# A change to a kernel

A Trainium2 kernel in raw Bass. Each change is traced through the code before it is run; then its result is given, and at the end why.

## The inputs

From the reference program:

~~~python
D_MODEL = 1024
BATCH = 1
SEQ = 512
DEPTH = 1
DEC_BATCH = 8
DEC_SEQ = 4
PAST_LEN = 2048
PAGE_SIZE = 128
HEAD_DIM = 64
H_SB = 8
H_DIL = 8
D_SB = H_SB * HEAD_DIM
D_DIL = H_DIL * HEAD_DIM
DIL_CONFIGS = ((128, 1), (512, 4), (2048, 16))
DIL_SPAN = 128
WIN_MAX = 2048
Q_BLOCK = 128
ROPE_THETA = 10000.0
SB_BIAS_INIT = -6.0
PEER_HEADS = 8
PEER_NKEYS = 128
PEER_N = PEER_NKEYS * PEER_NKEYS
PEER_DKEY = 256
PEER_TOPK = 16
PEER_TOKEN_BLOCK = 256
DN_ALPHA = (2.0 * DEPTH) ** 0.25
DN_BETA = (8.0 * DEPTH) ** -0.25
LN_EPS = 1e-5
kernel_name = 'hybrid_stickbreak_dilated_peer_step'
_drawn_inputs = setup_inputs
def setup_inputs(seed: int = 0) -> dict:
    key = jax.random.key(seed)
    ks = jax.random.split(key, 20)
    n_pages = PAST_LEN // PAGE_SIZE
    n_used = DEC_BATCH * n_pages
    n_pool = n_used + n_used // 4
    page_table = jax.random.permutation(ks[0], n_pool)[:n_used].reshape(DEC_BATCH, n_pages).astype(jnp.int32)
    n_buf = min(WIN_MAX, PAST_LEN)
    d_in = 3 * D_SB + 3 * D_DIL
    col_scale = jnp.concatenate([jnp.ones((2 * D_SB,)), jnp.full((D_SB,), DN_BETA),
                                 jnp.ones((2 * D_DIL,)), jnp.full((D_DIL,), DN_BETA)])
    w_in = jax.random.normal(ks[1], (D_MODEL, d_in), jnp.float32) * (D_MODEL ** -0.5) * col_scale[None, :]
    w_out = jax.random.normal(ks[2], (D_SB + D_DIL, D_MODEL), jnp.float32) * ((D_SB + D_DIL) ** -0.5) * DN_BETA
    return {
        'x_prompt': jax.random.normal(ks[3], (BATCH, SEQ, D_MODEL), jnp.float32),
        'x_sample': jax.random.normal(ks[4], (DEC_BATCH, DEC_SEQ, D_MODEL), jnp.float32),
        'cache_k_sb': jax.random.normal(ks[5], (n_pool, PAGE_SIZE, H_SB, HEAD_DIM), jnp.float32),
        'cache_v_sb': jax.random.normal(ks[6], (n_pool, PAGE_SIZE, H_SB, HEAD_DIM), jnp.float32) * DN_BETA,
        'page_table': page_table,
        'state_k_win': jax.random.normal(ks[7], (DEC_BATCH, n_buf, H_DIL, HEAD_DIM), jnp.float32),
        'state_v_win': jax.random.normal(ks[8], (DEC_BATCH, n_buf, H_DIL, HEAD_DIM), jnp.float32) * DN_BETA,
        'w_in': w_in,
        'w_out': w_out,
        'sb_logit_bias': SB_BIAS_INIT + 0.1 * jax.random.normal(ks[17], (H_SB,), jnp.float32),
        'ln1_g': 1.0 + 0.02 * jax.random.normal(ks[9], (D_MODEL,), jnp.float32),
        'ln1_b': 0.02 * jax.random.normal(ks[10], (D_MODEL,), jnp.float32),
        'peer_wq': jax.random.normal(ks[11], (D_MODEL, PEER_HEADS * PEER_DKEY), jnp.float32) * (D_MODEL ** -0.5),
        'peer_subkeys': jax.random.normal(ks[12], (2, PEER_NKEYS, PEER_DKEY // 2), jnp.float32) * ((PEER_DKEY // 2) ** -0.5),
        'peer_u': jax.random.normal(ks[13], (PEER_N, D_MODEL), jnp.float32) * (D_MODEL ** -0.5),
        'peer_v': jax.random.normal(ks[14], (PEER_N, D_MODEL), jnp.float32) * DN_BETA,
        'ln2_g': 1.0 + 0.02 * jax.random.normal(ks[15], (D_MODEL,), jnp.float32),
        'ln2_b': 0.02 * jax.random.normal(ks[16], (D_MODEL,), jnp.float32),
    }
def setup_inputs(seed=0):
    import zlib
    import numpy as np
    out = dict(_drawn_inputs(seed))
    spreads = {}
    factors = {'sb_logit_bias': 8.0, 'ln2_g': 2.86, 'ln2_b': 2.857}
    for name, (base, spread) in spreads.items():
        noise = np.random.default_rng([zlib.crc32(name.encode()), seed]).standard_normal(out[name].shape)
        drawn = base * np.exp(spread * noise) if base else spread * noise
        out[name] = jnp.asarray(drawn.astype(out[name].dtype))
    for name, factor in factors.items():
        out[name] = (out[name] * factor).astype(out[name].dtype)
    return out
~~~

## The kernel

This version passes the check below. Parts that the changes do not touch are left out, as marked.

~~~python
from contextlib import ExitStack
import numpy as np
import concourse.bass as bass
from concourse import mybir
F32 = mybir.dt.float32
F32R = mybir.dt.float32r
BF16 = mybir.dt.bfloat16
I32 = mybir.dt.int32
U32 = mybir.dt.uint32
ALU = mybir.AluOpType
ACT = mybir.ActivationFunctionType
AX_X = mybir.AxisListType.X
P = 128
# ... lines 14 to 16 left out
DB, DT = 8, 4
NS = DB * DT
N = SEQ + NS
NT = 5
NP = NT * P
H, HD = 8, 64
DH = H * HD
NPAIR = H // 2
PAGES = 16
N_POOL = 160
# ... lines 27 to 38 left out
SCALE = HD ** -0.5
# ... lines 40 to 42 left out
LOWEST = -3.0e38
# ... lines 44 to 52 left out
NW = NEAR + FAR
K_SLOTS = 8
# ... lines 55 to 64 left out
def constants():
    r = np.arange(P)
    ident = np.eye(P, dtype=np.float32)
    tri = (r[:, None] >= r[None, :]).astype(np.float32)
# ... lines 69 to 74 left out
        for dil in DILS[1:]:
# ... lines 76 to 106 left out
class Steps:
    def __init__(self, eng, sem):
        self.eng, self.sem, self.base, self.n = eng, sem, 0, 0
# ... lines 110 to 112 left out
    def wait(self, back=0):
        self.eng.wait_ge(self.sem, self.base + (self.n - back))
    def link(self, ins):
        self.do(ins)
        self.wait()
# ... lines 118 to 123 left out
def build(nc, x_prompt, x_sample, cache_k_sb, cache_v_sb, page_table, state_k_win, state_v_win,
# ... lines 125 to 128 left out
    with ExitStack() as ctx:
        kept = ctx.enter_context(nc.sbuf_tensor("kept", [P, KEPT], F32))
        pages_sb = ctx.enter_context(nc.sbuf_tensor("pages_sb", [1, DB * PAGES], I32))
        psum = ctx.enter_context(nc.psum_tensor("psum", [P, 8 * BANK], F32))
        gates_dram = nc.dram_tensor("gates_dram", [NCHUNK, P, NK * CHUNK], F32).ap()
        gelu_dram = nc.dram_tensor("gelu_dram", [SETS, P, ND], F32).ap()
        made = {}
# ... lines 136 to 142 stand in the diff
                 "dotted": "x_high", "added": "x_low", "rows_gelu": "proj_ready", "rows_gated": "qk_ready",
                 "u_rows_in_0": "sample_apart", "u_rows_in_1": "sb_logits", "u_rows_in_2": "x_t_ready",
# ... lines 145 to 151 stand in the diff
                made[name] = ctx.enter_context(nc.semaphore(name))
            return made[name]
# ... lines 154 to 170 left out
        def bank(b, n=1):
            return psum[:, b * BANK:(b + n) * BANK]
        x_nat = take(NT * D).rearrange("p (t d) -> p t d", t=NT)
        sq = take(5 * P)
        ident, tri, ones, diag, iota = (sq[:, i * P:(i + 1) * P] for i in range(5))
# ... lines 176 to 180 left out
        v_n = {k: take(NT * DH).rearrange("p (t d) -> p t d", t=NT) for k in ("sb", "dil")}
        q_s = {k: take(H * NS).rearrange("p (h s) -> p h s", h=H) for k in ("sb", "dil")}
        k_s = {k: take(NPAIR * NS).rearrange("p (c s) -> p c s", c=NPAIR) for k in ("sb", "dil")}
# ... lines 184 to 191 left out
        over = sem("stage_over")
        WITHOUT_POOL = (1, 4)
        stage = {}
        def end_stage(eng):
            name = eng.engine
            stage[name] = stage.get(name, 0) + 1
            if eng is nc.gpsimd and stage[name] in WITHOUT_POOL:
                return
            eng.drain().then_inc(over, 1)
            eng.wait_ge(over, 5 * stage[name] - len([n for n in WITHOUT_POOL if n <= stage[name]]))
# ... lines 202 to 210 stand in the diff
        steps = {}
        def own_steps(eng, name):
            if name not in steps:
                steps[name] = Steps(eng, sem(f"{name}_step"))
# ... lines 215 to 226 left out
        GROUPS = ("q_sb", "k_sb", "q_dil", "k_dil", "v_sb", "v_dil")
# ... lines 228 to 235 left out
        def proj_out(c, half, t):
            kind = GROUPS[c].split("_")[1]
# ... lines 238 to 240 left out
        def _(sp):
            sp.dma_start(sq, square).then_inc(sem("square_in"), 16)
            for t in range(4):
                sp.dma_start(x_nat[:, t, :], x_rows[:, t, :]).then_inc(sem(X_IN[t]), 16)
            sp.wait_ge(sem("tail_cleared"), 1)
            sp.dma_start(x_nat[0:NS, 4, :], xs_rows).then_inc(sem("small_in"), 16)
            sp.dma_start(cos_sb, cosine).then_inc(sem("angles_in"), 16)
            sp.dma_start(sin_sb, sine).then_inc(sem("angles_in"), 16)
            sp.dma_start(pages_sb[:, :], page_table.rearrange("b j -> (b j)").rearrange("(o n) -> o n", o=1))\
              .then_inc(sem("pages_in"), 16)
            for g in range(NG_IN):
                for e in range(2):
                    if g >= 1:
                        sp.wait_ge(sem("w_low"), 2 * (g - 1) + e + 1)
                    sp.dma_start(w_sb[e], w_in_g[2 * COLUMN[GROUPS[g // 2]] + g % 2, e]).then_inc(sem(f"w_in_{e}"), 16)
# ... lines 256 to 296 left out
                    pe.wait_ge(sem("proj_copied"), 10 * c + 10)
# ... lines 298 to 316 left out
                            pe.wait_ge(sem("proj_copied"), u - 3)
# ... lines 318 to 330 left out
        def _(act):
# ... lines 332 to 347 left out
            def q_copy(c):
                kind = GROUPS[c].split("_")[1]
# ... lines 350 to 370 left out
                            .then_inc(sem("proj_copied"), 1)
# ... lines 372 to 375 left out
        def _(dve):
# ... lines 377 to 384 left out
            def qk_copy(c):
                kind = GROUPS[c].split("_")[1]
# ... lines 387 to 398 left out
                dve.wait_ge(sem("proj_copied"), 10 * c + 10)
# ... lines 400 to 445 left out
        for engine in programs:
# ... lines 447 to 460 left out
        bias = small[:, 0:8]
# ... lines 462 to 482 left out
        def _(sp):
            sp.dma_start(bias, sb_logit_bias.rearrange("(o h) -> o h", o=1).to_broadcast([P, H]))\
              .then_inc(sem("counts_in"), 16)
            sp.dma_start(counts, count_prompt.rearrange("p (t k) -> p t k", t=4)).then_inc(sem("counts_in"), 16)
            window(sp, 0, 0, kw_first, "kw_in")
        @part("pool")
        def _(pool):
            pool.wait_ge(sem("counts_in"), 2 * 16)
            for n in range(MOVED):
                move_state(pool, n)
            pool.wait_ge(sem("v_sb_out"), 2 * 16)
            pool.wait_ge(sem("v_dil_out"), (1 + DB) * 16)
# ... lines 495 to 515 left out
                last.then_inc(sem("sb_out"), 1)
# ... lines 517 to 536 left out
        def _(act):
# ... lines 538 to 547 left out
                act.wait_ge(sem("sb_out"), h + 1)
# ... lines 549 to 552 left out
            for h in range(H):
# ... lines 554 to 556 left out
                act.activation(sb_z[h % 3], sb_z[h % 3], ACT.Exp).then_inc(sem("sb_weights"), 1)
# ... lines 558 to 561 left out
        def _(dve):
            dve.wait_ge(sem("counts_in"), 2 * 16)
            def logits(h):
                dve.wait_ge(sem("sb_scores"), h + 1)
                if h >= 3:
                    dve.wait_ge(sem("sb_out"), h - 2)
# ... lines 568 to 578 left out
            for h in range(H):
                if h + 1 < H:
                    logits(h + 1)
                dve.wait_ge(sem("sb_sums"), h + 1)
                dve.tensor_tensor(sb_z[h % 3], sb_z[h % 3], bank(3, 3)[:, 0:WIDE], ALU.subtract)\
# ... lines 584 to 589 stand in the diff
        dl_max, dl_neg, dl_sum, dl_inv = ([small[:, 64 + 16 * i + 4 * e:68 + 16 * i + 4 * e] for e in range(2)]
                                          for i in range(4))
        assert place[0] <= WORK + 6 * WIDE
        @part("pe")
        def _(pe):
            def scores(h):
                if h >= 1:
                    pe.wait_ge(sem("dl_logits"), 4 * h)
                else:
                    pe.wait_ge(sem("sb_logits"), H)
                    pe.wait_ge(sem("sb_exponents"), H)
# ... lines 601 to 604 left out
            def weigh(h):
# ... lines 606 to 614 left out
                last.then_inc(sem("dl_out"), 1)
# ... lines 616 to 631 left out
        def _(act):
            def exps(h):
                act.wait_ge(sem("dl_neg"), h + 1)
                for qb in range(KB):
                    a = PT_AT[qb] * P
                    x = dl_p[h % 2][:, a:a + (qb + 1) * P]
                    act.activation(x, x, ACT.Exp, bias=dl_neg[h % 2][:, qb:qb + 1],
                                   accum_out=dl_sum[h % 2][:, qb:qb + 1]).then_inc(sem("dl_exp"), 1)
            exps(0)
            for h in range(H):
                if h + 1 < H:
                    exps(h + 1)
                act.wait_ge(sem("dl_turn"), h + 1)
                if h >= 2:
                    act.wait_ge(sem("dl_out"), h - 1)
                act.activation(dl_t[h % 2], bank(4, 3)[:, 0:WIDE], ACT.Copy).then_inc(sem("dl_turned"), 1)
        @part("dve")
        def _(dve):
            dve.wait_ge(sem("counts_in"), 2 * 16)
            def logits(h):
# ... lines 652 to 655 left out
                    dve.wait_ge(sem("sb_out"), H - 1 + h)
                for qb in range(KB):
                    a, w = PT_AT[qb] * P, (qb + 1) * P
                    dve.tensor_tensor_reduce(out=dl_p[h % 2][:, a:a + w], in0=bank(qb)[:, 0:w], in1=counts[:, qb, 0:w],
                                             scale=SCALE, scalar=LOWEST, op0=ALU.add, op1=ALU.max,
                                             accum_out=dl_max[h % 2][:, qb:qb + 1]).then_inc(sem("dl_logits"), 1)
                dve.wait_ge(sem("dl_logits"), 4 * h + 4)
                dve.tensor_scalar(dl_neg[h % 2], dl_max[h % 2], -1.0, None, ALU.mult).then_inc(sem("dl_neg"), 1)
            def scale(h):
                dve.wait_ge(sem("dl_inverse"), h + 1)
                dve.wait_ge(sem("dl_out"), h + 1)
# ... lines 667 to 671 left out
            for h in range(H):
# ... lines 673 to 677 left out
                dve.reciprocal(dl_inv[h % 2], dl_sum[h % 2]).then_inc(sem("dl_inverse"), 1)
# ... lines 679 to 682 left out
        def _(pe):
            pe.wait_ge(sem("dl_out_scaled"), H)
            for t in range(4):
                for half in range(2):
                    u = 2 * t + half
                    if u >= 4:
                        pe.wait_ge(sem("o_t_copied"), u - 3)
                    for c in range(4):
                        last = pe.transpose(bank(u % 4)[:, c * P:(c + 1) * P],
                                            o_nat[:, t, (4 * half + c) * P:(4 * half + c + 1) * P], ident)
                    last.then_inc(sem("o_t_ready"), 1)
        @part("act")
        def _(act):
            act.wait_ge(sem("k_dil_out"), (1 + DB) * 16)
            for u in range(8):
                t, half = u // 2, u % 2
                act.wait_ge(sem("o_t_ready"), u + 1)
                act.activation(o_t[:, 4 * half:4 * half + 4, t * P:(t + 1) * P],
# ... lines 701 to 707 stand in the diff
        def to_rows(a):
            return a.rearrange("(o d) -> o d", o=1).to_broadcast([P, D])
        def norm_first(dve, st, x, g, count, r=P):
            for half in range(2):
                st.do(dve.bn_stats(stats[0:r, half, :], x[:, half * 512:(half + 1) * 512]))
            st.wait()
# ... lines 714 to 716 left out
        def norm_second(dve, st, x, b, count, r=P):
            dve.wait_ge(sem("deviation"), count)
            st.link(dve.reciprocal(inverse[0:r], deviation[0:r]))
            dve.scalar_tensor_tensor(x, x, inverse[0:r], b[0:r], ALU.mult, ALU.add).then_inc(sem("normed"), 1)
        def layer_norm(dve, st, x, g, b, count, r=P):
            norm_first(dve, st, x, g, count, r)
            norm_second(dve, st, x, b, count, r)
        HT = H * DT
        SW = PAGES * HT
# ... lines 726 to 737 stand in the diff
        ss_z = take(SW + HT)
        new_z, new_p = (take(DB * HT) for _ in range(2))
        new_e = ss_e[:, 0:DB * HT]
        QUAD = 4
        QUADS = PAGES // QUAD
        k_turned = [take(QUAD * DH).rearrange("p (c n) -> p c n", c=NPAIR) for _ in range(2)]
        q_page = take(HT)
        quad_rows = take(QUAD * P)
        page_logits = take(SW)
        mask_sb = page_logits[:, 0:DB * HT]
# ... lines 748 to 752 left out
        dw_rows = take(P)
        window_sb = take(WK)
        fresh_sb = take(DB * NS)
# ... lines 756 to 758 left out
        wo_sb = wo_tensor[:, :].rearrange("p (k n) -> p k n", k=KD)
        kw = work_era.enter_context(nc.sbuf_tensor("state_keys", [P, NW * DH], F32))[:, :].rearrange("p (m c) -> p m c", m=NW)
# ... lines 761 to 768 stand in the diff
        def pair_rows(pair):
            return slice(pair * 32, pair * 32 + PH_ROWS)
        def pair_heads(pair):
# ... lines 772 to 777 stand in the diff
        def more(b):
            return not (isinstance(b, int) and b >= DB - 1)
# ... lines 780 to 783 left out
        def _(sp):
            sp.dma_start(mask_sb[0:NS, :], mask_new).then_inc(sem("masks_in"), 16)
            sp.dma_start(window_sb, count_window).then_inc(sem("masks_in"), 16)
            sp.dma_start(fresh_sb, count_fresh).then_inc(sem("masks_in"), 16)
            for to, frm in ((row_g1, ln1_g), (row_b1, ln1_b)):
                sp.dma_start(to, to_rows(frm)).then_inc(sem("norms_in"), 16)
            def window_keys(b):
                sp.wait_ge(sem("kw_turned"), b + 1)
                window(sp, b, 0, kw, "kw_in")
            def window_values(b):
                sp.wait_ge(sem("dw_out"), b + 1)
# ... lines 795 to 804 stand in the diff
                        keys(b, K_SLOTS + s)
                    if s >= PAGES - K_SLOTS and pages and not (isinstance(b, int) and b == DB - 1):
                        keys(b + 1, s - (PAGES - K_SLOTS))
                    if s == 1 and more(b):
                        window_keys(b + 1)
                    if s == ROWS_AT and more(b):
# ... lines 811 to 825 stand in the diff
            pe.drain().then_inc(sem("quad_scored"), 2)
            pe.drain().then_inc(sem("quad_turned"), 1)
            pe.drain().then_inc(sem("values_used"), V_SLOTS)
            pe.drain().then_inc(sem("seq_out"), 1)
# ... lines 830 to 843 stand in the diff
                for pair in range(NPAIR):
                    last = pe.transpose(bank(j % 2)[:, pair * P:(pair + 1) * P],
                                        k_page[j % K_SLOTS][:, pair * P:(pair + 1) * P], ident)
# ... lines 847 to 861 left out
            def sums(b):
# ... lines 863 to 865 left out
                pe.matmul(bank(4), lhsT=ones, rhs=ss_c[:, HT:SW + HT], start=False, stop=True).then_inc(sem("seq_sums"), 1)
            def weigh(b, j):
# ... lines 868 to 873 left out
                for pair in range(NPAIR):
                    last = pe.matmul(bank(5)[pair_rows(pair), 0:P], lhsT=z_pages[:, j, pair_heads(pair)],
                                     rhs=v[:, pair_dims(pair)], start=(j == 0), stop=(j == PAGES))
                last.then_inc(sem("values_used" if j < PAGES else "seq_out"), 1)
            def turn_out(b):
                pe.wait_ge(sem("seq_rows"), b + 2)
                pe.wait_ge(sem("seq_stored"), 2 * b + 1)
                pe.wait_ge(sem("dw_stored"), 2 * min(b + 2, DB) + 1)
                pe.transpose(bank(4)[:, 0:P], pv_rows, ident).then_inc(sem("seq_turned"), 1)
# ... lines 883 to 893 stand in the diff
                    if 2 <= b <= 5:
# ... lines 895 to 906 left out
            def turn_weights(b):
                pe.wait_ge(sem("dw_scaled"), b + 1)
                for m in range(NW + 1):
                    w = P if m < NW else NS
                    last = pe.transpose(bank(6, 2)[0:w, m * P:(m + 1) * P], dw_p[:, m * P:m * P + w], ident)
                last.then_inc(sem("dw_turn"), 1)
# ... lines 913 to 919 stand in the diff
                        last = pe.matmul(bank(3)[pair_rows(pair), 0:P], lhsT=dw_t[:, m, pair_heads(pair)],
                                         rhs=v[:, pair_dims(pair)], start=(m == 0), stop=(m == NW))
# ... lines 922 to 936 stand in the diff
                    pe.wait_ge(sem("dw_turned"), t + 3)
# ... lines 938 to 942 left out
            def turn(b, pages, before):
                for s in range(PAGES):
                    if pages:
# ... lines 946 to 950 left out
                        if s == 0:
# ... lines 952 to 957 stand in the diff
                            weigh_window(b, ((0, 1, 2), (3, 4, 5), (6, 7))[s - OUT_W_AT])
# ... lines 959 to 979 left out
        def _(pool):
            def values(b, j):
                g = PAGES * b + j
                page = pool.value_load(pages_sb[0:1, g:g + 1], min_val=0, max_val=N_POOL - 1)
# ... lines 984 to 986 left out
            pool.wait_ge(sem("pages_in"), 16)
            for b in range(DB + 1):
                if b < DB:
# ... lines 990 to 993 left out
                    pool.tensor_copy(q_page.rearrange("p (h t) -> p h t", h=H), q_s["sb"][:, :, b * DT:(b + 1) * DT])\
# ... lines 995 to 998 left out
        @part("act")
# ... lines 1000 to 1009 stand in the diff
                if m < NW - 1:
# ... lines 1011 to 1022 stand in the diff
                act.activation(deviation, mean_var[:, 1:2], ACT.Sqrt, bias=eps).then_inc(sem("deviation"), 1)
            def quad_copy(b, g):
                act.wait_ge(sem("quad_scored"), QUADS * b + g + 3)
                act.wait_ge(sem("quad_turned"), QUADS * b + g + 1)
                act.activation(quad_rows, bank(2), ACT.Copy).then_inc(sem("quad_copied"), 1)
            def turn(b, pages, before):
                for s in range(PAGES):
                    if pages:
                        if s % QUAD == 0:
                            act.wait_ge(sem("quad_scored"), QUADS * b + s // QUAD + 1)
                        act.wait_ge(sem("page_turned"), PAGES * b + s + 1 + K_SLOTS)
                        act.activation(k_turned[s // QUAD % 2][:, :, s % QUAD * P:(s % QUAD + 1) * P], bank(s % 2).rearrange("p (c n) -> p c n", c=NPAIR), ACT.Copy)\
# ... lines 1035 to 1040 stand in the diff
                        if s >= KEYS_AT and (s - KEYS_AT) % 2 == 0 and more(b):
                            key_copy(b + 1, s - KEYS_AT)
# ... lines 1043 to 1046 left out
                    if s == 0:
# ... lines 1048 to 1050 left out
                        act.activation(ss_e, ss_e, ACT.Ln, bias=1.0).then_inc(sem("seq_log"), 1)
                    if s == EXP_AT:
                        act.wait_ge(sem("seq_exponents"), b)
                        act.activation(ss_z[:, 0:SW], ss_z[:, 0:SW], ACT.Exp).then_inc(sem("weights_ready"), 1)
# ... lines 1055 to 1058 left out
        def _(dve):
            st = own_steps(dve, "dve")
            dve.memset(eps, EPS).then_inc(sem("eps_set"), 1)
            dve.memset(bank(5)[:, 0:P], 0.0).then_inc(sem("banks_cleared"), 1)
            dve.memset(bank(6, 2), 0.0).then_inc(sem("banks_cleared"), 1)
            dve.memset(bank(2), 0.0).then_inc(sem("banks_cleared"), 1)
            st.link(dve.tensor_copy(bias_ht, bias.rearrange("p (h o) -> p h o", o=1).to_broadcast([P, H, DT])))
            st.do(dve.memset(new_z, 0.0))
            st.do(dve.memset(new_p, 0.0))
            flat_bias = small[:, 8:40]
# ... lines 1069 to 1084 stand in the diff
            dve.drain().then_inc(sem("seq_stored"), 1)
            dve.drain().then_inc(sem("dw_turned"), 1)
            dve.drain().then_inc(sem("dw_stored"), 1)
            dve.drain().then_inc(sem("dw_rows"), 1)
            def window_logits(b):
# ... lines 1090 to 1092 left out
                dve.tensor_tensor_reduce(out=dw_p[:, 0:WK], in0=bank(6, 2)[:, 0:WK], in1=window_sb,
                                         scale=SCALE, scalar=LOWEST, op0=ALU.add, op1=ALU.max, accum_out=dw_max)\
                    .then_inc(sem("dw_logits"), 1)
                st.wait()
# ... lines 1097 to 1101 left out
                dve.tensor_scalar(dw_top, dw_top, -1.0, None, ALU.mult).then_inc(sem("dw_top"), 1)
            def normalise(b):
# ... lines 1104 to 1106 left out
                dve.tensor_scalar(dw_p, dw_p, dw_inv, None, ALU.mult).then_inc(sem("dw_scaled"), 1)
# ... lines 1108 to 1111 left out
            def window_rows(b):
                dve.wait_ge(sem("dw_out"), b + 2)
                dve.tensor_copy(dw_rows, bank(3)[:, 0:P]).then_inc(sem("dw_rows"), 1)
            def window_store(b):
                dve.wait_ge(sem("dw_rows_turned"), b + 1)
                out = bank(4)[:, 0:P].rearrange("p (c n) -> p c n", c=NPAIR)
                for e in range(2):
                    r = slice(64 * e, 64 * e + 64)
                    dve.tensor_scalar(o_t[r, 4:8, bass.ds(b * DT + SEQ, DT)], out[r, :, e * DT:(e + 1) * DT],
                                      1.0, None, ALU.mult).then_inc(sem("dw_stored"), 1)
            def keep_quad(b, g):
# ... lines 1123 to 1125 left out
                dve.tensor_copy(page_logits[:, g * QUAD * HT:(g + 1) * QUAD * HT].rearrange("p (j c n) -> p j c n", j=QUAD, c=NPAIR),
                                bank(2).rearrange("p (j c n) -> p j c n", j=QUAD, c=NPAIR)[:, :, :, 0:PH_ROWS])\
# ... lines 1128 to 1133 stand in the diff
                                         ALU.mult, ALU.add).then_inc(sem("seq_logits"), 1)
                dve.tensor_scalar(ss_z[:, SW:SW + HT], by_b(new_z)[:, bass.ds(b, 1), :].rearrange("p o n -> p (o n)"),
# ... lines 1136 to 1149 stand in the diff
                    .then_inc(sem("residual"), 1)
            def window_step(b, s):
# ... lines 1152 to 1160 left out
                    window_store(b)
                if s > KEYS_AT and (s - KEYS_AT) % 2 == 1 and more(b):
# ... lines 1163 to 1168 stand in the diff
                        page_step(b, s)
                    if pages and s not in (TOP_AT, NORM_AT, KEYS_AT):
# ... lines 1171 to 1182 left out
            def page_step(b, s):
                if True:
                    if s == 0:
# ... lines 1186 to 1192 left out
                        for step in (2, 4, 8, 16):
                            w = SW + HT - step * HT
                            ins = dve.tensor_tensor(ss_c[:, 0:w], ss_c[:, 0:w], ss_c[:, step * HT:SW + HT], ALU.add)
# ... lines 1196 to 1202 left out
            def close(b, pages, before):
# ... lines 1204 to 1209 left out
                if before:
                    dve.wait_ge(sem("seq_turned"), b)
                    out = bank(4)[:, 0:P].rearrange("p (c n) -> p c n", c=NPAIR)
                    for e in range(2):
                        r = slice(64 * e, 64 * e + 64)
                        dve.tensor_scalar(o_t[r, 0:4, bass.ds((b - 1) * DT + SEQ, DT)], out[r, :, e * DT:(e + 1) * DT],
                                          1.0, None, ALU.mult).then_inc(sem("seq_stored"), 1)
            over_sequences(turn)
        for engine in programs:
# ... lines 1219 to 1233 left out
        def _(sp):
            for to, frm in ((row_g, ln1_g), (row_b, ln1_b)):
                sp.dma_start(to, to_rows(frm)).then_inc(sem("norms_in"), 16)
# ... lines 1237 to 1242 stand in the diff
                for piece in range(PIECES):
                    move_state(pool, n, piece, PIECES)
        @part("pe")
        def _(pe):
            def turn(t):
                pe.wait_ge(sem("normed"), t + 1)
                for half in range(2):
                    u = 2 * t + half
                    if u >= 4:
                        pe.wait_ge(sem("h1_low"), u - 3)
                    for k in range(4):
                        last = pe.transpose(bank(4 + u % 4)[:, k * P:(k + 1) * P],
                                            x_nat[:, t, (4 * half + k) * P:(4 * half + k + 1) * P], ident)
                    last.then_inc(sem("h1_t_ready"), 1)
            for k in range(KD):
                for j in range(4):
                    last = pe.matmul(bank(0)[j * NS:(j + 1) * NS, 0:D // 4], lhsT=o_t[:, k, SEQ:N],
                                     rhs=wo_sb[:, k, j * (D // 4):(j + 1) * (D // 4)], start=(k == 0), stop=(k == KD - 1))
            last.then_inc(sem("mixed"), 1)
            for t in range(NT):
                turn(t)
        @part("act")
        def _(act):
            for t in range(NT):
                if t == 1:
                    act.wait_ge(sem("variance"), NT)
                    act.activation(deviation[0:NS], mean_var[0:NS, 1:2], ACT.Sqrt, bias=eps[0:NS]).then_inc(sem("deviation"), 1)
                for half in range(2):
                    u = 2 * t + half
                    act.wait_ge(sem("h1_t_ready"), u + 1)
                    if t < NTD:
                        act.activation(h1_f[:, 4 * half:4 * half + 4, t * P:(t + 1) * P],
                                       bank(4 + u % 4).rearrange("p (k n) -> p k n", k=4), ACT.Copy)
                    act.activation(h1_tile(0, slice(4 * half, 4 * half + 4), t),
                                   bank(4 + u % 4).rearrange("p (k n) -> p k n", k=4), ACT.Copy).then_inc(sem("h1_high"), 1)
# ... lines 1278 to 1300 left out
        for engine in programs:
# ... lines 1302 to 1326 left out
        def top16(dve, st, values, rest, out, index, n, chunk=None):
# ... lines 1328 to 1350 left out
        def _(sp):
            for g in range(2, NWQ):
                sp.wait_ge(sem("w_low"), 2 * NG_IN + g - 1)
                sp.dma_start(wq_sb[g % 2], wq_g[g]).then_inc(sem(f"w_in_{g % 2}"), 16)
# ... lines 1355 to 1545 left out
            def turn(t):
                pass
# ... lines 1548 to 1567 left out
        def _(pool):
            pool.wait_ge(sem("ijg_ready"), NT)
            for p in range(2):
                pool.indirect_dma_start(out=first_rows[p], out_offset=None, in_=peer_u,
                                        in_offset=bass.IndirectOffsetOnAxis(ap=idx_t[:, p:p + 1], axis=0))\
                    .then_inc(sem(f"u_rows_in_{p}"), 16)
# ... lines 1574 to 1606 left out
            def turn(t):
                pe.wait_ge(sem("ijg_ready"), t + 3)
                if t >= 2:
                    pe.wait_ge(sem("table_copied"), 4 * TILE_CHUNKS * (t - 1) + 3)
                for x in range(3):
                    last = pe.transpose(bank(0)[:, x * P:(x + 1) * P], ijg[:, x, :], ident)
                last.then_inc(sem("ijg_turn"), 1)
# ... lines 1614 to 1685 left out
            def turn(t):
                act.wait_ge(sem("ijg_turn"), t + 1)
                act.activation(ijg_t[:, :, t * P:(t + 1) * P], bank(0)[:, 0:3 * P].rearrange("p (x n) -> p x n", x=3), ACT.Copy)\
                    .then_inc(sem("ijg_turned"), 1)
# ... lines 1690 to 1905 left out
        def _(dve):
# ... lines 1907 to 1944 left out
            def add(q, p):
# ... lines 1946 to 2001 left out
        def _(act):
            for i, t in enumerate(LAST_ORDER):
                r = rows_of(t)
                act.wait_ge(sem("variance"), NT + i + 1)
                act.activation(deviation[0:r], mean_var[0:r, 1:2], ACT.Sqrt, bias=eps[0:r]).then_inc(sem("deviation"), 1)
        @part("dve")
        def _(dve):
            st = own_steps(dve, "dve")
            dve.wait_ge(sem("norms_in"), 6 * 16)
            dve.wait_ge(sem("added"), PLACES * SETS)
            for i, t in enumerate(LAST_ORDER):
                r = rows_of(t)
                if t == NT - 1:
                    dve.wait_ge(sem("f_turned"), 1)
                if t < NTD:
                    dve.wait_ge(sem("y_tile"), t + 1)
                f = y_t if t == NTD else bank(2 * t if t < NTD else 6, 2)[0:r]
                dve.scalar_tensor_tensor(x_nat[0:r, t, :], x_nat[0:r, t, :], ALPHA, f, ALU.mult, ALU.add).then_inc(sem("residual"), 1)
                dve.wait_ge(sem("residual"), NT + 3 + i + 1)
                layer_norm(dve, st, x_nat[0:r, t, :], row_g2, row_b2, NT + i + 1, r)
        @part("sp")
        def _(sp):
            for i, t in enumerate(LAST_ORDER):
                sp.wait_ge(sem("normed"), NT + i + 1)
                to = y_rows[t] if t < 4 else y_sample.rearrange("b t d -> (b t) d")
                sp.dma_start(to, x_nat[0:rows_of(t), t, :]).then_inc(sem("y_out"), 16)
        @part("sp")
        def _(sp):
            sp.wait_ge(sem("y_out"), NT * 16)
            sp.wait_ge(sem("window_moved"), (MOVED + (2 * DB - MOVED) * PIECES) * 16)
# ... lines 2032 to 2036 left out
        def _(eng):
            run(programs["sp"], eng)
        @block.tensor
        def _(eng):
            run(programs["pe"], eng)
        @block.scalar
        def _(eng):
            run(programs["act"], eng)
        @block.vector
        def _(eng):
            run(programs["dve"], eng)
        @block.gpsimd
        def _(eng):
            run(programs["pool"], eng)
# ... lines 2051 to 2055 left out
def kernel(**inputs):
# ... lines 2057 to 2063 left out
    for name, a in given.items():
        arrays[f"in_{name}_dram"] = a
        args.append(nc.dram_tensor(f"in_{name}_dram", a.shape, mybir.dt.from_np(a.dtype), kind="ExternalInput").ap())
    for i, shape in enumerate(_OUTS):
        args.append(nc.dram_tensor(f"out_{i}_dram", shape, F32, kind="ExternalOutput").ap())
# ... lines 2069 to 2071 left out
~~~

## The check

Each version is built for the chip and then run in the instruction-level simulator with its race detector on. The run must end, and the outputs must be finite and agree with the reference within bounds. A version can fail by a data race, a semaphore race, a deadlock, NaN or inf, wrong values, a read of memory that it has not written, or a refusal by the build. The simulator fills memory that was never written with NaN and refuses most reads of bytes that still belong to an earlier tile.

## Change 1, to the kernel above

~~~diff
--- before.py
+++ after.py
@@ -136,7 +136,6 @@
         AGAIN = {"early_in_0": "dl_out_scaled", "early_in_1": "dl_scores", "early_turned": "dl_turn",
                  "early_copied": "dl_turned", "early_hidden": "o_t_copied", "early_gelu": "o_t_ready",
                  "early_out_0": "x_prompt_in", "early_out_1": "counts_in",
-                 "dw_rows": "dl_neg", "dw_rows_turned": "dl_inverse", "vw_in": "dl_out",
                  "sample_scores": "tail_cleared", "sample_rows_in": "square_in",
                  "pick_made": "proj_copied", "best_less": "sb_scores", "gate_exp": "sb_weights",
                  "ijg_ready": "qk_copied_dve", "ijg_turn": "q_copied_act", "ijg_turned": "staged_cleared",
@@ -145,7 +144,7 @@
                  "u_rows_in_3": "angles_in", "u_rows_in_4": "roped", "v_rows_in_0": "sb_exponents",
                  "v_rows_in_1": "sb_log", "v_rows_in_2": "sb_out", "v_rows_in_3": "sb_out_copied",
                  "v_rows_in_4": "sb_softplus", "gates_in_0": "sb_sums", "gates_in_1": "dl_exp"}
-        ON_FROM = {"kw_in": ("x_in_1", 16)}
+        ON_FROM = {"kw_in": ("x_in_1", 16), "vw_in": ("x_in_2", 16), "dw_rows": ("x_in_3", 16)}
         def sem(name):
             name = AGAIN.get(name, ON_FROM.get(name, (name, 0))[0])
             if name not in made:
@@ -202,9 +201,6 @@
         def clear_semaphores(sp):
             for name in AGAIN.values():
                 sp.sem_clear(sem(name))
-            sp.drain().then_inc(sem("cleared"), 1)
-        def await_cleared(eng):
-            eng.wait_ge(sem("cleared"), 1)
         programs = {"sp": [], "pe": [], "act": [], "dve": [], "pool": []}
         def part(engine):
             return programs[engine].append
@@ -584,6 +580,21 @@
                     .then_inc(sem("sb_exponents"), 1)
                 if h + 1 < H:
                     softplus(h + 1)
+        k_page = [v_n[kind][:, t, :] for kind in ("sb", "dil") for t in range(K_SLOTS // 2)]
+        cache_k = cache_k_sb.rearrange("g p h d -> g p (h d)")
+        def key_page(sp, g):
+            page = sp.value_load(pages_sb[0:1, g:g + 1], min_val=0, max_val=N_POOL - 1)
+            sp.dma_start(k_page[g % K_SLOTS], cache_k[bass.ds(page, 1)].rearrange("o p c -> (o p) c"))\
+                .then_inc(sem(f"k_page_{g % K_SLOTS}"), 16)
+        @part("sp")
+        def _(sp):
+            sp.wait_ge(sem("pages_in"), 16)
+            sp.wait_ge(sem("sb_out"), H)
+            for j in range(K_SLOTS // 2):
+                key_page(sp, j)
+            sp.wait_ge(sem("dl_out"), H)
+            for j in range(K_SLOTS // 2, K_SLOTS):
+                key_page(sp, j)
         PT_AT = (0, 1, 3, 6)
         dl_p = [take(WIDE, WORK)] + [take(WIDE)]
         dl_t = [take(WIDE) for _ in range(2)]
@@ -701,7 +712,6 @@
                                bank(u % 4).rearrange("p (c n) -> p c n", c=4), ACT.Copy).then_inc(sem("o_t_copied"), 1)
         for engine in programs:
             programs[engine].append(end_stage)
-            programs[engine].append(clear_semaphores if engine == "sp" else await_cleared)
         stats = small[:, 64:76].rearrange("p (g s) -> p g s", g=2)
         mean_var, deviation, inverse = small[:, 80:82], small[:, 84:85], small[:, 88:89]
         eps = small[:, 92:93]
@@ -726,12 +736,12 @@
         SUMS_AT, EXP_AT, PV_AT = 4, 5, 6
         TOP_AT, EXP_W_AT, NORM_AT, TURN_W_AT, OUT_W_AT = 2, 3, 4, 5, 6
         KEYS_AT, ROWS_AT, STORE_AT = 9, 10, 11
+        NEW_LOG_AT, NEW_SOFTPLUS_AT, NEW_SUMS_AT, NEW_EXP_AT, NEW_WEIGHTS_AT = 1, 3, 4, 6, 7
         WK = NW * P
         V_SLOTS = 8
         PH_ROWS = 2 * DT
         work_era.close()
         take_in(work_era, "sample", ALL_COLUMNS - SAMPLE - KD * D - NW * DH)
-        k_page = [v_n[kind][:, t, :] for kind in ("sb", "dil") for t in range(K_SLOTS // 2)]
         v_page = [take(DH) for _ in range(V_SLOTS)]
         ss_e = take(SW)
         ss_p, ss_c = take(SW + HT), take(SW + HT)
@@ -761,8 +771,8 @@
         kw_t = take(NW * DH).rearrange("p (c n) -> p c n", c=NPAIR)
         row_g1, row_b1 = take(D), take(D)
         MIX_AT, NORM_1_AT, DEVIATION_AT, NORM_2_AT = 7, 11, 12, 13
+        new_bank = bank(5)[:, P:P + DB * HT]
         z_pages = ss_z.rearrange("p (j n) -> p j n", j=PAGES + 1)
-        cache_k = cache_k_sb.rearrange("g p h d -> g p (h d)")
         cache_v = cache_v_sb.rearrange("g p h d -> g p (h d)")
         def by_b(a):
             return a.rearrange("p (b n) -> p b n", b=DB)
@@ -772,6 +782,8 @@
             return slice(pair * PH_ROWS, (pair + 1) * PH_ROWS)
         def pair_dims(pair):
             return slice(pair * P, (pair + 1) * P)
+        def key_bank(b, m):
+            return bank(3 + m % 2 if b == 0 else 3)
         def over_sequences(turn):
             for b in range(DB + 1):
                 turn(b, b < DB, b >= 1)
@@ -795,10 +807,8 @@
                 window(sp, b, 1, vw, "vw_in")
             def keys(b, j):
                 g = PAGES * b + j
-                page = sp.value_load(pages_sb[0:1, bass.ds(g, 1)], min_val=0, max_val=N_POOL - 1)
                 sp.wait_ge(sem("page_turned"), g + 1)
-                sp.dma_start(k_page[j % K_SLOTS], cache_k[bass.ds(page, 1)].rearrange("o p c -> (o p) c"))\
-                    .then_inc(sem(f"k_page_{j % K_SLOTS}"), 16)
+                key_page(sp, g)
             def turn(b, pages):
                 for s in range(PAGES):
                     if s < PAGES - K_SLOTS and pages:
@@ -811,15 +821,9 @@
                         window_values(b + 1)
                     if isinstance(b, int) and b == 0 and s < KD:
                         sp.dma_start(wo_sb[:, s, :], w_out[s * P:(s + 1) * P, :]).then_inc(sem("w_out_in"), 16)
-            sp.wait_ge(sem("pages_in"), 16)
-            for j in range(K_SLOTS):
-                keys(0, j)
             window_values(0)
-            turn(0, True)
-            with sp.Fori(0, DB - 2) as i:
-                turn(i + 1, True)
-            turn(DB - 1, True)
-            turn(DB, False)
+            for b in range(DB + 1):
+                turn(b, b < DB)
         @part("pe")
         def _(pe):
             pe.drain().then_inc(sem("page_turned"), K_SLOTS)
@@ -830,14 +834,6 @@
             pe.drain().then_inc(sem("kw_turned"), 1)
             pe.drain().then_inc(sem("dw_out"), 1)
             pe.drain().then_inc(sem("dw_scores"), 1)
-            pe.wait_ge(sem("banks_cleared"), 3)
-            out = by_b(bank(6)[0:NS, 0:DB * HT])
-            for pair in range(NPAIR):
-                last = pe.matmul(out[:, :, pair * 8:(pair + 1) * 8].rearrange("p b (e t) -> p b e t", e=2),
-                                 lhsT=k_s["sb"][:, pair, :],
-                                 rhs=q_s["sb"][:, 2 * pair:2 * pair + 2, :].rearrange("p e (b t) -> p b e t", t=DT),
-                                 start=True, stop=True)
-            last.then_inc(sem("new_scores"), 1)
             def turn_page(b, j):
                 pe.wait_ge(sem(f"k_page_{j % K_SLOTS}"), 32 * b + 16 * (j // K_SLOTS) + 16)
                 pe.wait_ge(sem("page_copied"), PAGES * b + j + 1)
@@ -883,11 +879,13 @@
             def turn_keys(b, m):
                 if m == 0:
                     pe.wait_ge(sem("kw_in"), ON_FROM["kw_in"][1] + 64 * b + 64)
-                    pe.wait_ge(sem("dw_rows"), b + 1)
-                else:
+                    pe.wait_ge(sem("dw_rows"), ON_FROM["dw_rows"][1] + b + 1)
+                elif b == 0 and m >= 2:
+                    pe.wait_ge(sem(f"kw_copied_{m % 2}"), m // 2)
+                elif b >= 1:
                     pe.wait_ge(sem(f"kw_copied_{(m - 1) % 2}"), (4 - (m - 1) % 2) * b + (m - 1) // 2 + 1)
                 for pair in range(NPAIR):
-                    last = pe.transpose(bank(3)[:, pair * P:(pair + 1) * P], kw[:, m, pair * P:(pair + 1) * P], ident)
+                    last = pe.transpose(key_bank(b, m)[:, pair * P:(pair + 1) * P], kw[:, m, pair * P:(pair + 1) * P], ident)
                 last.then_inc(sem("kw_turned" if m == NW - 1 else "kw_turn"), 1)
             def window_scores(b, ranges):
                 if ranges[0][0] == 0:
@@ -913,7 +911,7 @@
             def weigh_window(b, ms):
                 if ms[0] == 0:
                     pe.wait_ge(sem("dw_turned"), b + 2)
-                    pe.wait_ge(sem("vw_in"), 64 * b + 64)
+                    pe.wait_ge(sem("vw_in"), ON_FROM["vw_in"][1] + 64 * b + 64)
                 for m in ms:
                     v = vw[:, m, :] if m < NW else v_n["dil"][:, 4, :]
                     for pair in range(NPAIR):
@@ -922,15 +920,23 @@
                 if ms[-1] == NW:
                     last.then_inc(sem("dw_out"), 1)
             def turn_rows(b):
-                pe.wait_ge(sem("dw_rows"), b + 2)
+                pe.wait_ge(sem("dw_rows"), ON_FROM["dw_rows"][1] + b + 2)
                 if not (isinstance(b, int) and b == 0):
                     pe.wait_ge(sem("seq_exponents"), b)
                 pe.transpose(bank(4)[:, 0:P], dw_rows, ident).then_inc(sem("dw_rows_turned"), 1)
             for m in range(NW):
                 turn_keys(0, m)
-            pe.wait_ge(sem("new_softplus"), 1)
-            pe.matmul(bank(7)[:, 0:DB * HT], lhsT=tri, rhs=new_p, start=True, stop=True).then_inc(sem("new_sums"), 1)
-            pe.wait_ge(sem("new_exponents"), 1)
+            out = by_b(new_bank[0:NS, :])
+            for pair in range(NPAIR):
+                last = pe.matmul(out[:, :, pair * 8:(pair + 1) * 8].rearrange("p b (e t) -> p b e t", e=2),
+                                 lhsT=k_s["sb"][:, pair, :],
+                                 rhs=q_s["sb"][:, 2 * pair:2 * pair + 2, :].rearrange("p e (b t) -> p b e t", t=DT),
+                                 start=True, stop=True)
+            last.then_inc(sem("new_scores"), 1)
+            pe.wait_ge(sem("banks_cleared"), 3)
+            def new_sums():
+                pe.wait_ge(sem("new_softplus"), 1)
+                pe.matmul(new_bank, lhsT=tri, rhs=new_p, start=True, stop=True).then_inc(sem("new_sums"), 1)
             def mix(t, k):
                 if k == 0:
                     pe.wait_ge(sem("w_out_in"), KD * 16)
@@ -952,6 +958,8 @@
                             window_scores(b, ((0, BANK),))
                         if s == 1:
                             window_scores(b, ((BANK, WK - BANK), (WK, NS)))
+                        if b == 0 and s == NEW_SUMS_AT:
+                            new_sums()
                         if s == TURN_W_AT:
                             turn_weights(b)
                         if OUT_W_AT <= s < OUT_W_AT + 3:
@@ -1000,10 +1008,14 @@
         def _(act):
             st = own_steps(act, "act")
             act.drain().then_inc(sem("page_copied"), 2)
-            act.wait_ge(sem("new_logits"), 1)
-            st.link(act.activation(new_e[0:NS], new_z[0:NS], ACT.Abs))
-            st.link(act.activation(new_e[0:NS], new_e[0:NS], ACT.Exp, scale=-1.0))
-            act.activation(new_e[0:NS], new_e[0:NS], ACT.Ln, bias=1.0).then_inc(sem("new_log"), 1)
+            def new_log():
+                act.wait_ge(sem("new_logits"), 1)
+                st.link(act.activation(new_e[0:NS], new_z[0:NS], ACT.Abs))
+                st.link(act.activation(new_e[0:NS], new_e[0:NS], ACT.Exp, scale=-1.0))
+                act.activation(new_e[0:NS], new_e[0:NS], ACT.Ln, bias=1.0).then_inc(sem("new_log"), 1)
+            def new_weights():
+                act.wait_ge(sem("new_exponents"), 1)
+                act.activation(new_z[0:NS], new_z[0:NS], ACT.Exp).then_inc(sem("new_weights"), 1)
             def key_copy(b, m):
                 if m == 0:
                     act.wait_ge(sem("dw_scores"), b + 1)
@@ -1011,12 +1023,10 @@
                     act.wait_ge(sem("kw_turn"), (NW - 1) * b + m + 1)
                 else:
                     act.wait_ge(sem("kw_turned"), b + 2)
-                act.activation(kw_t[:, :, m * P:(m + 1) * P], bank(3).rearrange("p (c n) -> p c n", c=NPAIR), ACT.Copy)\
+                act.activation(kw_t[:, :, m * P:(m + 1) * P], key_bank(b, m).rearrange("p (c n) -> p c n", c=NPAIR), ACT.Copy)\
                     .then_inc(sem("kw_copied_0"), 1)
             for m in range(0, NW, 2):
                 key_copy(0, m)
-            act.wait_ge(sem("new_exponents"), 1)
-            act.activation(new_z[0:NS], new_z[0:NS], ACT.Exp).then_inc(sem("new_weights"), 1)
             act.wait_ge(sem("eps_set"), 1)
             def deviate(t):
                 act.wait_ge(sem("variance"), t + 1)
@@ -1035,6 +1045,10 @@
                             .then_inc(sem("page_copied"), 1)
                         if s >= QUAD and s % QUAD == 0:
                             quad_copy(b, s // QUAD - 1)
+                        if b == 0 and s == NEW_LOG_AT:
+                            new_log()
+                        if b == 0 and s == NEW_WEIGHTS_AT:
+                            new_weights()
                         if s == EXP_W_AT:
                             act.wait_ge(sem("dw_top"), b + 1)
                             act.activation(dw_p, dw_p, ACT.Exp, bias=dw_top, accum_out=dw_sum).then_inc(sem("dw_exp"), 1)
@@ -1069,16 +1083,6 @@
             st.do(dve.memset(dw_t, 0.0))
             turned = bank(6, 2).rearrange("p (m c n) -> p m c n", m=NW + 1, c=NPAIR)
             weights = dw_t.rearrange("p m (c n) -> p m c n", c=NPAIR)
-            dve.wait_ge(sem("masks_in"), 3 * 16)
-            st.wait()
-            st.link(dve.tensor_tensor(by_b(mask_sb)[0:NS], by_b(mask_sb)[0:NS],
-                                      flat_bias[0:NS].rearrange("p (o n) -> p o n", o=1).to_broadcast([NS, DB, HT]), ALU.add))
-            dve.wait_ge(sem("new_scores"), 1)
-            dve.scalar_tensor_tensor(new_z[0:NS], bank(6)[0:NS, 0:DB * HT], SCALE, mask_sb[0:NS], ALU.mult, ALU.add)\
-                .then_inc(sem("new_logits"), 1)
-            dve.wait_ge(sem("new_log"), 1)
-            dve.scalar_tensor_tensor(new_p[0:NS], new_z[0:NS], 0.0, new_e[0:NS], ALU.max, ALU.add)\
-                .then_inc(sem("new_softplus"), 1)
             dve.drain().then_inc(sem("seq_logits"), 1)
             dve.drain().then_inc(sem("quad_kept"), 1)
             dve.drain().then_inc(sem("seq_rows"), 1)
@@ -1128,6 +1132,8 @@
                     .then_inc(sem("quad_kept"), 1)
             def logits(b):
                 dve.wait_ge(sem("quad_kept"), QUADS * b + QUADS + 1)
+                if b == 0:
+                    dve.wait_ge(sem("new_weights"), 1)
                 dve.scalar_tensor_tensor(ss_z[:, 0:SW].rearrange("p (j n) -> p j n", j=PAGES),
                                          page_logits.rearrange("p (j n) -> p j n", j=PAGES), SCALE,
                                          flat_bias.rearrange("p (o n) -> p o n", o=1).to_broadcast([P, PAGES, HT]),
@@ -1136,14 +1142,24 @@
                                   1.0, None, ALU.mult).then_inc(sem("seq_logits"), 1)
             def key_copy(b, m):
                 dve.wait_ge(sem("kw_turn"), (NW - 1) * b + m + 1)
-                dve.tensor_copy(kw_t[:, :, m * P:(m + 1) * P], bank(3).rearrange("p (c n) -> p c n", c=NPAIR))\
+                dve.tensor_copy(kw_t[:, :, m * P:(m + 1) * P], key_bank(b, m).rearrange("p (c n) -> p c n", c=NPAIR))\
                     .then_inc(sem("kw_copied_1"), 1)
             for m in range(1, NW, 2):
                 key_copy(0, m)
-            dve.wait_ge(sem("new_sums"), 1)
-            dve.tensor_tensor(new_z[0:NS], new_z[0:NS], bank(7)[0:NS, 0:DB * HT], ALU.subtract)\
-                .then_inc(sem("new_exponents"), 1)
-            dve.wait_ge(sem("new_weights"), 1)
+            dve.wait_ge(sem("masks_in"), 3 * 16)
+            st.wait()
+            st.link(dve.tensor_tensor(by_b(mask_sb)[0:NS], by_b(mask_sb)[0:NS],
+                                      flat_bias[0:NS].rearrange("p (o n) -> p o n", o=1).to_broadcast([NS, DB, HT]), ALU.add))
+            dve.wait_ge(sem("new_scores"), 1)
+            dve.scalar_tensor_tensor(new_z[0:NS], new_bank[0:NS], SCALE, mask_sb[0:NS], ALU.mult, ALU.add)\
+                .then_inc(sem("new_logits"), 1)
+            def new_softplus():
+                dve.wait_ge(sem("new_log"), 1)
+                dve.scalar_tensor_tensor(new_p[0:NS], new_z[0:NS], 0.0, new_e[0:NS], ALU.max, ALU.add)\
+                    .then_inc(sem("new_softplus"), 1)
+            def new_exponents():
+                dve.wait_ge(sem("new_sums"), 1)
+                dve.tensor_tensor(new_z[0:NS], new_z[0:NS], new_bank[0:NS], ALU.subtract).then_inc(sem("new_exponents"), 1)
             def residual(t):
                 dve.wait_ge(sem("mixed"), t + 1)
                 dve.scalar_tensor_tensor(x_nat[:, t, :], x_nat[:, t, :], ALPHA, bank(6, 2), ALU.mult, ALU.add)\
@@ -1163,6 +1179,10 @@
                     key_copy(b + 1, s - KEYS_AT)
             def turn(b, pages, before):
                 for s in range(PAGES):
+                    if b == 0 and s == NEW_SOFTPLUS_AT:
+                        new_softplus()
+                    if b == 0 and s == NEW_EXP_AT:
+                        new_exponents()
                     if pages and s in (TOP_AT, NORM_AT, KEYS_AT):
                         window_step(b, s)
                     if before:
@@ -1237,6 +1257,7 @@
             sp.dma_start(keys_n, peer_subkeys.rearrange("c k d -> k c d")).then_inc(sem("small_in"), 16)
             for g in range(2):
                 sp.dma_start(wq_sb[g], wq_g[g]).then_inc(sem(f"w_in_{g}"), 16)
+            clear_semaphores(sp)
         @part("pool")
         def _(pool):
             for n in range(MOVED, 2 * DB):
~~~

### Trace

1. The hunks in order.
- AGAIN loses `dw_rows`, `dw_rows_turned` and `vw_in`. ON_FROM gains `vw_in` on `x_in_2` and `dw_rows` on `x_in_3`, both from 16.
- The `cleared` semaphore and `await_cleared` go. `clear_semaphores` moves from the end of the attention stage to the SP part beside the `wq_sb` loads.
- `k_page` (aliasing `v_n`), `cache_k` and `key_page` move up. A new SP part loads pages 0 to 7 during attention.
- SP's `Fori` becomes a Python loop.
- `new_bank` is bank 5, columns 128 to 383. `key_bank` alternates banks 3 and 4 for b = 0.
- The rest of the new-token chain after the scores (log, softplus, sums, exponents, weights) is spread over turn 0 on PE, ACT and DVE.

2. Rebased counters. `dw_rows` starts at 16 from one x load and the DVE drain makes it 17. `turn_keys(0, 0)` waits 16+0+1 = 17. After `window_rows(0)` it is 18, and `turn_rows(0)` waits 16+0+2 = 18. The last sequence, b = 7, waits 25 in `turn_rows`, and the drain plus eight copies give 16+9 = 25. `vw_in` waits 16+64 = 80 for b = 0 and 16+512 = 528 for b = 7, the same form as `kw_in`. Increments on `x_in_2` and `x_in_3` from the first x load are finished two stages earlier. `dw_rows_turned` now has a fresh semaphore, and `window_store` waits b+1 on it. The counts agree.

3. Key banks for b = 0. The formula `(4 - (m - 1) % 2)` implies 4 even and 3 odd copies, so NW is 7. PE: m = 0 goes to bank 3, m = 1 to bank 4 with no wait, m = 2 to bank 3 after `kw_copied_0` >= 1 (ACT copied m = 0), m = 3 to bank 4 after `kw_copied_1` >= 1 (DVE copied m = 1), m = 6 to bank 3 after `kw_copied_0` >= 3 (m = 4 copied). The readers use `key_bank(b, m)` with `kw_turn` m+1, and for m = 6 with `kw_turned` 2. For b >= 1 everything is in bank 3, with the old waits. Bank 4's next writer on PE is `turn_rows(0)`, which waits `dw_rows` 18. DVE issues that copy after its m = 5 key copy has run, and PE's m = 6 transpose and window scores come between. No collision is visible.

4. Bank 5: may PE write `new_bank` while DVE still clears `bank(5)[:, 0:P]`? The wait `banks_cleared` 3 now follows the new-score matmuls. But these follow `turn_keys(0, 0)`, which waits 17 on `dw_rows`. The seventeenth comes from a `dve.drain()` issued after all three memsets, and a drain waits for an idle engine. The engines are therefore apart. The four score matmuls use disjoint columns, each a whole group, so clearing each other's bits loses nothing.

5. The chain in turn 0. DVE, before its turn, makes `new_logits` from bank 5. ACT at s = 1 makes `new_log`. DVE at s = 3 makes `new_softplus`. PE at s = 4 waits for it and overwrites `new_bank`, so DVE's bank read is finished. DVE at s = 6 waits `new_sums`. ACT at s = 7 waits `new_exponents`, and DVE's `logits(0)` waits `new_weights`. Is there a cycle? DVE's s = 2 needs PE's s = 1 scores, ACT's s = 3 needs DVE's s = 2, DVE's s = 4 needs ACT's s = 3, PE's s = 5 needs DVE's s = 4. Each wait points to an earlier step, so none closes.

6. Scratch in that chain. `mask_sb` lies in `page_logits`; DVE reads it before the first `keep_quad` overwrite in its own order, and `new_log` has been waited for between. `new_e` is in `ss_e`, whose page work belongs to `before`, false for b = 0 (the guards are partly left out). `new_p` is memset on all 128 partitions, so the `tri` matmul reads nothing unwritten. `weigh` reaches bank 5 only for a preceding sequence, after this chain.

7. SP loop. `keys(0, 8)` waits `page_turned` 9: the drain's 8 plus page 0's turn, which frees slot 0. `keys(1, 0)`, g = 16, waits 17, i.e. page 8 turned. The initial eight loads needed only the drain; they are now issued earlier under other waits. `f"k_page_{j % K_SLOTS}"` still gets two increments of 16 per sequence, fitting PE's 32b+16. `pages_in` is waited for before `value_load`.

8. What guards the early overwrite of `v_n`? `k_page` 0 to 3 are `v_n["sb"][:, 0..3, :]`, and 4 to 7 the same tiles of `dil`. SP waits `sem("sb_out"), H` = 8, then `dl_out` 8. These close the reads by PE's weigh matmuls.
`v_n` holds the projected values, and the code has another set of transfers: `v_sb_out`, 2 DMAs, and `v_dil_out`, 1+8 DMAs. Their completion is waited for by Pool: `pool.wait_ge(sem("v_sb_out"), 2 * 16)` and `pool.wait_ge(sem("v_dil_out"), (1 + DB) * 16)`, after its state moves. Formerly SP's page loads came after `end_stage`, where Pool's drain, behind those waits, had to arrive (stage 2 is not in `WITHOUT_POOL`). That chained "values stored" to "slots overwritten".

9. Is there another chain to SP's new part? The new part waits `pages_in`, `sb_out` and `dl_out` only. `sb_out` comes from PE, which depends on ACT and DVE. Their printed waits in this stage name `counts_in`, `sb_scores`, `sb_sums` and the like; ACT's `k_dil_out` wait covers keys, and comes later. The end of stage 1 omits Pool, and an engine drain there does not wait for an earlier DMA's data. The Trainium skill's DMA page, under "Two DMAs through the same engine are not ordered", names the completion semaphore as the order that a kernel author has. The DMA issue lines for the value stores are left out, so their source being `v_n` rests on the names and the place of Pool's waits. On the printed lines, the cache page writes into `v_n["sb"]` tiles 0 to 3 are unordered with the value-store reads of the same bytes. The same holds for `dil`.

10. The moved clear. It stands in stage 4, before SP's drain in `end_stage`, so PE, ACT and DVE see it before stage 5. Pool skips that end (`WITHOUT_POOL` has 4). Its `sem("ijg_ready")`, formerly `qk_copied_dve`, could be met by an old count unless another stage end lies between; those lines are left out. Old waits on the cleared names belong to stages 1 and 2, which Pool joined at the ends of 2 and 3.

11. Weighing. The new chain, banks and counters hold. The early page loads bypass Pool's waits on `v_sb_out` and `v_dil_out`, the only printed closure for the stores out of `v_n`. That would be met first, during attention, and the race detector needs only the missing order. The clear without Pool is a later and weaker candidate. The forecast is a data race on `v_n`; the remaining doubt is a wait for the value stores in the unprinted lines.

Verdict before the run: it fails with a data race (chance of passing: 30 in 100).

### Result

The version failed with a data race.

~~~text
RaceCondition: Single-core race (core 0)
WRITE(attention) without proper synchronization with prior op READ(attention) that updates v_sb_out to 16, but this WRITE only waited on v_sb_out >= 0. Both are SDMA packets (numbered per (queue, engine) ring, over the whole run, in the order their producers registered them): prior is packets on SWDGE queue 0 (qPoolDynamic) engines 0,1,2,3,4,5,6,7,8,9,10,11,12,13,14,15 (#11 on engine 0); current is packets on HWDGE queue of SP (qSPDynamicHW) engines 0,1,2,3,4,5,6,7,8,9,10,11,12,13,14,15 (#39 on engine 0): different DMA queues, and nothing but a waited semaphore orders packets across queues. Re [cut]
Prior Instruction I-16184 :  PL DMACopy wait:S[proj_copied]>=50 out=[dt.float32@out_3_dram_set:[[512, 128], [65536, 4], [1, 512]]] in=[dt.float32@attention_set:[[6144, 128], [512, 4], [1, 512]]] queue=qPoolDynamic mode=Copy oob_is_err=True cce_op=AluOpType.bypass single_packet=False ant_dge_precooked=False  update:S[v_sb_out]+=16
Current Instruction I-131 :  SP DMACopy out=[dt.float32@attention_set:[[6144, 128], [1, 512]], R64[SP_bcreg0_lo:SP_bcreg0_hi]] in=[dt.float32@in_cache_k_sb_dram_set:R[SP_tmp_129][[512, 128], [1, 512]], R64[SP_bcreg0_lo:SP_bcreg0_hi]] queue=qSPDynamicHW mode=Copy oob_is_err=True cce_op=AluOpType.bypass single_packet=False ant_dge_precooked=True  update:S[k_page_0]+=16
~~~

## Trying a fix

Steps 8 and 9 found this: pool's DMACopy I-16184, whose completion takes `v_sb_out` to 16, still reads `attention_set` when SP's I-131 writes slot `k_page_0` having waited on `v_sb_out` >= 0. The `dil` slots need the same repair through `v_dil_out`. The message is cut at "Re".

~~~diff
--- before.py
+++ after.py
@@ -590,7 +590,9 @@
         def _(sp):
             sp.wait_ge(sem("pages_in"), 16)
+            sp.wait_ge(sem("v_sb_out"), 2 * 16)
             sp.wait_ge(sem("sb_out"), H)
             for j in range(K_SLOTS // 2):
                 key_page(sp, j)
+            sp.wait_ge(sem("v_dil_out"), (1 + DB) * 16)
             sp.wait_ge(sem("dl_out"), H)
             for j in range(K_SLOTS // 2, K_SLOTS):
~~~

SP now waits for 32 on `v_sb_out` and 144 on `v_dil_out`, the full counts that Pool already awaits, so every value store has finished reading before its slots are overwritten. The stores likely depend only on projection work, so no cycle should form. The remaining risk is a fault hidden behind this one: the moved clear without Pool, or the bank 5 chain. Both traced clean on the printed lines, so a pass is favoured. Chance of passing: 81 in 100.

The patched version failed with a semaphore race.

~~~text
SemaphoreRace: Pool (I-18193) waits for semaphore $141 qk_copied_dve >= 5 but is not ordered after SP (I-2143) (cleared it to 0), which can make it false again: on hardware the wait may pass before that, after it, or never.
~~~

### A second try, on top of the first

The first race is gone, so that cause and patch held; a second fault, which it hid, now shows. `AGAIN` maps `ijg_ready` to `qk_copied_dve`. Pool's I-18193 is `pool.wait_ge(sem("ijg_ready"), NT)`, hence >= 5; SP's I-2143 is the `sem_clear` of that name. The change moved `clear_semaphores(sp)` into stage 4 and removed `await_cleared`. `WITHOUT_POOL` holds 4, so Pool leaves that stage without waiting on `over` and can meet the old projection count. Step 10 had named this risk. A repair can put the clear before a join that Pool takes. Stage 3 supplies one: the old counts ended by stage 2, and Pool waits for 15 - 1 = 14 on `over`, which needs SP's drain. Restoring `cleared`, or Pool's join at stage 4, would undo more.

~~~diff
--- before.py
+++ after.py
@@ -827,4 +827,5 @@
             for b in range(DB + 1):
                 turn(b, b < DB)
+            clear_semaphores(sp)
         @part("pe")
         def _(pe):
@@ -1260,5 +1261,4 @@
             for g in range(2):
                 sp.dma_start(wq_sb[g], wq_g[g]).then_inc(sem(f"w_in_{g}"), 16)
-            clear_semaphores(sp)
         @part("pool")
         def _(pool):
~~~

The clear now precedes SP's drain at the end of stage 3, and all five engines join there, so every later wait on a reused name is ordered after it. Waits on the old counts are closed by the end of stage 2. The new risk is a reused name that stage 3 already needs in a left-out line; the three known ones no longer stand in `AGAIN`. No count of `over` changes, so a pass is likely. Chance of passing: 87 in 100.

The patched version passed the check.

The pass confirms that both faults are gone together; the `v_dil_out` wait was not tested alone, and the patched version was not run on a chip. It cures them: both races lacked a real order. It gives up overlapping the early loads with unfinished value stores, and the clear's place beside the `wq_sb` loads.

"Both traced clean on the printed lines" is false: step 10 left the clear open. That stage 3 needs no reused name rested on left-out lines.

## Why change 1 failed

Nothing but a waited semaphore orders DMAs on different queues, as the message says; the Trainium skill's DMA page names the completion semaphore. A count of PE's matmuls says nothing of a store's read. Before the change, Pool's drain at the end of stage 2, behind its waits for both stores, protected the value tiles.

The run after the first try showed a second fault. Where a reused semaphore is cleared and its old count could meet a new wait, that wait must be ordered after the clear. Before the change, SP cleared right after the end of stage 2 and each of the other four engines waited on `cleared`. A clear in stage 4 is ordered for PE, ACT and DVE by that stage's end, but not for Pool. Stage 3's end binds all five.

A chip can be harmed too: nothing there orders the store and the page load, so cache keys could be stored as values. Pool's wait could pass on an old count and let its row gather start before the indices are ready. Whether the timing meets either is not run.

The trace in hindsight. The forecast was right, by the right cause. Step 8 decided it, and step 9 ruled out another chain to SP.

One slip: step 7 says the first eight loads "needed only the drain". The old code also had `sp.wait_ge(sem("pages_in"), 16)` and stood after `end_stage`, as step 8 itself uses.

Steps 8 and 9 rested on unprinted store lines. The first message settles that doubt for `sb`: source `attention_set`, queue `qPoolDynamic`. The `dil` pair stays likely.

Step 10's second candidate was a real fault, hidden by the first: with the value stores awaited, the check refused the clear in the stage whose end Pool skips. "Later" was right; "weaker" was not.

To carry over. When loads into reused buffers move ahead of a stage end, list every earlier reader of those bytes, outgoing DMAs on other queues included. Check that the loading engine is ordered, itself or through a chain, after the completion of each compute reader and of each DMA on another queue that reads them. When a semaphore clear moves, check that the old waits and increments on each cleared name are ordered before it, and that each new wait and increment is ordered after it, by a stage end that the engine joins or by another chain.
